# A change to a kernel

A Trainium2 kernel in Tile for eight cores. Each change is traced through the code before it is run; then its result is given, and at the end why.

## The inputs

From the reference program:

~~~python
D_MODEL = 1024
BATCH = 1
SEQ = 256
DEPTH = 2
N_MIXERS = 2
N_CONV_LAYERS = (DEPTH + 1) // 2
N_DELTA_LAYERS = DEPTH // 2
RMS_EPS = 1e-6
LN_EPS = 1e-5
CONV_WIDTH = 31
N_HEADS = 8
HEAD_DIM = D_MODEL // N_HEADS
KEY_DIM = N_HEADS * HEAD_DIM
VAL_DIM = N_HEADS * HEAD_DIM
QKV_DIM = 2 * KEY_DIM + VAL_DIM
N_DIRS = 2
IN_PROJ_DIM = QKV_DIM + VAL_DIM + 2 * N_DIRS * N_HEADS
SHORT_CONV = 5
CHUNK = 64
D_FF = ((8 * D_MODEL // 3 + 127) // 128) * 128
N_EXPERTS = 8
TOP_K = 2
D_FF_EXPERT = 7 * D_MODEL // 2
kernel_name = "hybrid_conformer_gdn_moe_encoder"
~~~

The reference program's inputs, by name, type and shape, before any split over the cores:

~~~text
x: bfloat16 [1, 256, 1024]
mix_norm: bfloat16 [2, 1024]
ffn_norm: bfloat16 [2, 1024]
cf_pw1_w: bfloat16 [1, 1024, 2048]
cf_pw1_b: bfloat16 [1, 2048]
cf_dw_w: bfloat16 [1, 31, 1024]
cf_dw_b: bfloat16 [1, 1024]
cf_ln_g: bfloat16 [1, 1024]
cf_ln_b: bfloat16 [1, 1024]
cf_pw2_w: bfloat16 [1, 1024, 1024]
cf_pw2_b: bfloat16 [1, 1024]
ffn_w_gate: bfloat16 [1, 1024, 2816]
ffn_w_up: bfloat16 [1, 1024, 2816]
ffn_w_down: bfloat16 [1, 2816, 1024]
gdn_w_in: bfloat16 [1, 1024, 4128]
gdn_conv_w: bfloat16 [1, 5, 3072]
gdn_a_log: bfloat16 [1, 2, 8]
gdn_dt_bias: bfloat16 [1, 2, 8]
gdn_o_norm: bfloat16 [1, 128]
gdn_w_out: bfloat16 [1, 1024, 1024]
moe_router: bfloat16 [1, 1024, 8]
moe_w_gate: bfloat16 [1, 8, 1024, 3584]
moe_w_up: bfloat16 [1, 8, 1024, 3584]
moe_w_down: bfloat16 [1, 8, 3584, 1024]
final_norm: bfloat16 [1024]
~~~

## The kernel

This version passes the check below. Parts that the changes do not touch are left out, as marked.

~~~python
import numpy as np
from concourse import mybir
import concourse.bass as bass
BF = mybir.dt.bfloat16
F32 = mybir.dt.float32
FR = mybir.dt.float32r
HF = mybir.dt.float16
AF = mybir.ActivationFunctionType
OP = mybir.AluOpType
AX = mybir.AxisListType
ALL8 = ("core_a", "core_b", "hbm")
G = [list(range(8))]
P = 128
# ... lines 14 to 27 left out
F32C = ("identf",)
FIRST = ("ident", "ones")
def _consts():
    p = np.arange(P)[:, None]
    f = np.arange(P)[None, :]
    mats = {
        "ident": (p == f),
        "ones": np.ones((P, P)),
        "identf": (p == f),
# ... lines 37 to 46 left out
    arr = [np.concatenate([np.asarray(mats[n], np.float32) for n in grp], axis=1)
# ... lines 48 to 57 left out
def kernel(tc, ins, outs):
    nc = tc.nc
    V, S, T, GP, SY = nc.vector, nc.scalar, nc.tensor, nc.gpsimd, nc.sync
# ... lines 61 to 66 left out
    es = ExitStack()
    with es:
        cp = es.enter_context(tc.sbuf_pool(name="cp", bufs=1))
        wl = es.enter_context(tc.sbuf_pool(name="wl", bufs=1))
        ac = es.enter_context(tc.sbuf_pool(name="ac", bufs=1))
        pp_cm = tc.psum_pool(name="pp", bufs=8)
        pp = pp_cm.__enter__()
        psum = {"pool": pp}
        mid_cm = tc.sbuf_pool(name="mid", bufs=1, side="right")
        mid = mid_cm.__enter__()
        early = tc.sbuf_pool(name="early", bufs=1)
        ew = early.__enter__()
        def dep(a, b, sync=True):
            tc.add_manual_dep(a.ins, b.ins.name,
                              mybir.DependencyInfo(mybir.DependencyClass.Sync if sync else mybir.DependencyClass.NoSync,
                                                   mybir.DependencyReason.DATA), reason="order")
        act = {"set": None, "last": None, "anchor": None}
        def table(name):
            if act["set"] == name:
                return
            ld = S.preload_act_table_set(name)
            if act["last"] is not None:
                dep(ld, act["last"], False)
            act.update(set=name, last=ld, anchor=ld)
        LNE, SIL = "natural_log_exp_and_others", "silu_and_others"
        def actf(name, **kw):
            table(name)
            i = S.activation(**kw)
            if act["anchor"] is not None:
                dep(i, act["last"], False)
            act["last"] = i
# ... lines 98 to 100 left out
        def bulk(fn, us):
            bulkq.append((fn, us))
        def issue(us, anchor):
            while bulkq and us > 0:
                fn, t = bulkq.pop(0)
                i = fn()
                if anchor is not None:
                    dep(i, anchor)
                us -= t
        def bank(name, dt=F32):
            return psum["pool"].tile([P, 512 if dt == F32 else 1024], dt, name=name, tag="b")
        wz = cp.tile([P, 512], BF, name="wz")
        V.memset(wz[:], 0.0)
        def keep_warm(n, after):
            ps = bank("warm")
            for _ in range(n):
                dep(T.matmul(ps[:], lhsT=wz[:, 0:P], rhs=wz[:], start=True, stop=True), after, False)
        def allgather(dst, src):
            with tc.collective(replica_groups=G, shared_outs=[dst], sems=1) as cc:
                (r,) = cc.sems
                cc.remote_dma_broadcast_einops(dst, src, remote_sem=r, repeat="R p f -> S p R f")
                cc.wait_inc(r, 16, acquire=[dst])
        def alltoall(dst, src):
            with tc.collective(replica_groups=G, shared_outs=[dst], sems=1) as cc:
                (r,) = cc.sems
                cc.remote_dma_broadcast_einops(dst, src, remote_sem=r, rearrange="R p S f -> S p R f")
                cc.wait_inc(r, 16, acquire=[dst])
        C = {}
        ctile = {}
        grp = ([n for n in names if n in F32C], FIRST, [n for n in names if n not in F32C + FIRST])
        def load_consts(w, eng):
            cst = cp.tile([P, len(grp[w]) * P], F32 if w == 0 else BF, name="cst%d" % w)
            eng.dma_start(out=cst[:], in_=cdram[w][:, :])
            for i, n in enumerate(grp[w]):
                C[n] = cst[:, i * P:(i + 1) * P]
        rows = cp.tile([P, P], BF, name="rows")
        V.memset(rows[:], 0.0)
        rows_a = cp.tile([33, P], BF, name="rows_a")
        rows_m = cp.tile([16, P], BF, name="rows_m")
        rows_n = cp.tile([24, P], BF, name="rows_n")
        def k8(ap):
            return ap.rearrange("l (k p) -> (l k) p", p=P)
        xs = ew.tile([32, 1024], BF, name="xs")
        SY.dma_start(out=xs[:], in_=ins["x"][0])
        load_consts(1, SY)
        SY.dma_start(out=rows_m[:], in_=k8(ins["mix_norm"][:, :]))
        SY.dma_start(out=rows_a[0:31, :], in_=ins["cf_dw_w"][0])
        GP.dma_start(out=rows[64:65, :], in_=ins["cf_dw_b"][:, :])
        GP.dma_start(out=rows[32:40, :], in_=k8(ins["cf_ln_g"][:, :]))
        GP.dma_start(out=rows[40:48, :], in_=k8(ins["cf_ln_b"][:, :]))
        GP.dma_start(out=rows[48:56, :], in_=k8(ins["cf_pw2_b"][:, :]))
        GP.dma_start(out=rows[113:114, :], in_=ins["gdn_o_norm"][:, :])
        pid = nc.partition_id()
# ... lines 154 to 160 stand in the diff
        selp = cp.tile([8, 4], HF, name="selp")
        SY.dma_start(out=selp[:], in_=sdram[:, bass.ds((pid % 2) * 4, 4)])
        iotah = cp.tile([P, 256], HF, name="iotah")
        SY.dma_start(out=iotah[:], in_=idram[:, :])
        rows3 = cp.tile([15, P], BF, name="rows3")
        for j in range(3):
            SY.dma_start(out=rows3[5 * j:5 * j + 5, :],
                         in_=ins["gdn_conv_w"][0][:, bass.ds(pid * P + j * 1024, P)])
        identb, onesb = C["ident"], C["ones"]
        cols = cp.tile([P, P], F32, name="cols")
        nrm = cp.tile([P, 40], F32, name="nrm")
        identh = cp.tile([P, P], HF, name="identh")
        ident256 = cp.tile([P, P], BF, name="ident256")
        onesm = cp.tile([P, P], BF, name="onesm")
        epsb = cp.tile([P, 4], F32, name="epsb")
        for i, v in enumerate((1024.0 * 1e-6, 1e-5, 1e-6, 1.0)):
            V.memset(epsb[:, i:i + 1], v)
        pw2 = ew.tile([P, 8, 1024], BF, name="pw2")
        pw2v = ins["cf_pw2_w"][0].rearrange("(k p) n -> p k n", p=P)
        fg = ew.tile([P, 8, 352], BF, name="fg")
        fu = ew.tile([P, 8, 352], BF, name="fu")
        fd = ew.tile([P, 3, 1024], BF, name="fd")
        FK = (128, 128, 96)
        win = mid.tile([P, 8, 4, P], BF, name="win")
        winv = ins["gdn_w_in"][0].rearrange("(k p) n -> p k n", p=P)
        wg = mid.tile([P, 8, 32], BF, name="wg")
        al = cp.tile([P, 2], BF, name="al")
        dtb = cp.tile([P, 2], BF, name="dtb")
        rt = cp.tile([P, 8, 8], BF, name="rt")
        wout = mid.tile([P, 8, 1024], BF, name="wout")
# ... lines 191 to 196 stand in the diff
            v = ins[n][0].rearrange("(k p) n -> p k n", p=P)
            for k in range(0, 8, 4):
                bulk(dma(t[:, k:k + 4, :], v[:, k:k + 4, :]), 1.1)
        for k in range(3):
            bulk(dma(fd[:FK[k], k, :], ins["ffn_w_down"][0, k * P:k * P + FK[k], :]), 0.75)
        bulk(dma(wg[:], winv[:, :, 4096:4128]), 0.2)
        bulk(dma(al[:], ins["gdn_a_log"][0].rearrange("d h -> (d h)").partition_broadcast(P)), 0.05)
        bulk(dma(dtb[:], ins["gdn_dt_bias"][0].rearrange("d h -> (d h)").partition_broadcast(P)), 0.05)
        bulk(dma(rt[:], ins["moe_router"][0].rearrange("(k p) e -> p k e", p=P)), 0.1)
        for w in (0, 2):
            cst = cp.tile([P, len(grp[w]) * P], F32 if w == 0 else BF, name="cst%d" % w)
            for i, n in enumerate(grp[w]):
                C[n] = cst[:, i * P:(i + 1) * P]
            bulk(dma(cst[:], cdram[w][:, :]), 0.6)
        for j in (1, 0, 2, 3):
            bulk(dma(win[:, :, j, :], winv[:, :, bass.ds(pid * P + j * 1024, P)]), 1.6)
        MW = {}
        def load_moe(pool, e, which, tag=None, into=None):
            name = "m%s%d" % (which, e)
            if which == "d":
                t = into or pool.tile([P, 7, 1024], BF, name=name, tag=tag or name)
                v = ins["moe_w_down"][0, e].rearrange("(k p) n -> p k n", p=P)
                pieces = [(dma(t[:, k:k + 2, :], v[:, k:k + 2, :]), 1.6) for k in (0, 2, 4)] + [(dma(t[:, 6, :], v[:, 6, :]), 0.8)]
            else:
                t = into or pool.tile([P, 8, 896], BF, name=name, tag=tag or name)
                v = ins["moe_w_gate" if which == "g" else "moe_w_up"][0, e].rearrange("(k p) n -> p k n", p=P)
                pieces = [(dma(t[:, k:k + 2, :], v[:, k:k + 2, :]), 1.4) for k in range(0, 8, 2)]
# ... lines 224 to 226 left out
        for k in range(0, 8, 2):
            bulk(dma(wout[:, k:k + 2, :], woutv[:, k:k + 2, :]), 1.6)
# ... lines 229 to 235 left out
        V.tensor_scalar(out=nrm[:, 0:16], in0=nrp[:, 0:16], scalar1=32.0, scalar2=None, op0=OP.mult)
# ... lines 237 to 243 left out
        def rms_stats(xt, tag):
            sq = ac.tile([P, 8, 32], BF, name="sq" + tag, tag="sq")
            S.activation(out=sq[:], in_=xt[:], func=AF.Square)
            ps = bank("st" + tag)
            for k in range(8):
                mm = T.matmul(ps[:, 0:32], lhsT=onesb[:], rhs=sq[:, k, :], start=(k == 0), stop=(k == 7))
            keep_warm(7, mm)
            r = ac.tile([P, 32], F32, name="r" + tag, tag="r")
            V_r(r[:], ps[:, 0:32], 0)
            return r
        last = {}
        def rmsnorm(xt, g0, tag, dt=HF):
            xg = ac.tile([P, 8, 32], F32, name="xg" + tag, tag="xg")
            V.tensor_tensor(out=xg[:], in0=xt[:], in1=nrm[:, g0:g0 + 8].unsqueeze(2).to_broadcast([P, 8, 32]), op=OP.mult)
            if tag == "0":
                V.tensor_copy(cols_a[:], nrp[:, 16:49])
            r = rms_stats(xt, tag)
            h = ac.tile([P, 8, 32], dt, name="h" + tag, tag="h")
            last["h"] = V.tensor_tensor(out=h[:], in0=xg[:], in1=r[:].unsqueeze(1).to_broadcast([P, 8, 32]), op=OP.mult)
            return h
        def gather_h(h, tag):
            ha = ac.tile([P, 8, 256], HF, name="ha" + tag, tag="ha", bufs=2)
            allgather(ha[:], h[:].rearrange("p a b -> p (a b)"))
            return ha[:].rearrange("p r (k t) -> p r k t", k=8)
        def hk(ha, k, t0=0, t1=8):
            return ha[:, t0:t1, k, :]
# ... lines 270 to 276 stand in the diff
        ba = ew.tile([P, 1], F32, name="ba")
        V.tensor_scalar(out=ba[:], in0=cols_a[:, 31:32], scalar1=2.0 ** -7, scalar2=None, op0=OP.mult)
        colp = bank("colp", BF)
        up = ew.tile([P, 256 + 30], HF, name="up")
        V.memset(up[:], 0.0)
        diag = ew.tile([P, 31, P], BF, name="diag")
        for k in range(31):
            if k % 5 < 3:
                dg = V.tensor_scalar(out=diag[:, k, :], in0=identb[:], scalar1=cols_a[:, k:k + 1], scalar2=None, op0=OP.mult)
                dep(dg, last["h"], False)
            else:
                S.activation(out=diag[:, k, :], in_=identb[:], func=AF.Copy, scale=cols_a[:, k:k + 1])
        pa, pbk = bank("pa"), bank("pbk")
        for k in range(8):
            mm = T.matmul(pbk[:, 0:256], lhsT=pw1[:, k, P:256], rhs=hk(ha, k), start=(k == 0), stop=(k == 7))
        for k in range(8):
            mm = T.matmul(pa[:, 0:256], lhsT=pw1[:, k, 0:P], rhs=hk(ha, k), start=(k == 0), stop=(k == 7))
        keep_warm(3, mm)
        table(SIL)
        sg = ew.tile([P, 256], F32, name="sg", tag="sg")
        actf(SIL, out=sg[:], in_=pbk[:, 0:256], func=AF.Tanh, bias=hb[:], scale=0.5)
        ua = ew.tile([P, 256], F32, name="ua", tag="cv")
        V.tensor_scalar(out=ua[:], in0=pa[:, 0:256], scalar1=2.0 ** -7, scalar2=ba[:], op0=OP.mult, op1=OP.add)
        upi = V.scalar_tensor_tensor(out=up[:, 15:271], in0=sg[:], scalar=1.0, in1=ua[:], op0=OP.add, op1=OP.mult)
        dep(T.transpose(colp[:, 0:P], rows[:], identb[:]), mm, False)
        T.transpose(colp[:, P:P + 24], rows_n[:], identb[0:24, 0:24])
        dep(V.tensor_copy(cols[:], colp[:, 0:P]), upi, False)
        V.tensor_scalar(out=nrm[:, 16:40], in0=colp[:, P:P + 24], scalar1=32.0, scalar2=None, op0=OP.mult)
        pc = bank("pc")
        for k in range(31):
            mm = T.matmul(pc[:, 0:256], lhsT=diag[:, k, :], rhs=up[:, k:k + 256], start=(k == 0), stop=(k == 30))
        keep_warm(6, mm)
# ... lines 309 to 313 left out
        issue(8, cvi)
        table(LNE)
        V.tensor_copy(cr[:, :, 0:32], crx[:])
        S.activation(out=cr[:, :, 32:64], in_=crx[:], func=AF.Square)
        pst = bank("pst")
        for k in range(8):
            mm = T.matmul(pst[:, 0:64], lhsT=onesm[:], rhs=cr[:, k, :], start=(k == 0), stop=(k == 7))
        keep_warm(8, mm)
        msq = ew.tile([P, 32], F32, name="msq")
        S.activation(out=msq[:], in_=pst[:, 0:32], func=AF.Square)
        var = ew.tile([P, 32], F32, name="var")
        V.tensor_tensor(out=var[:], in0=pst[:, 32:64], in1=msq[:], op=OP.subtract)
        V.tensor_scalar(out=var[:], in0=var[:], scalar1=0.0, scalar2=None, op0=OP.max)
# ... lines 327 to 334 left out
        V.tensor_tensor(out=ln[:], in0=crx[:], in1=b8(pst[:, 0:32]), op=OP.subtract)
        V.tensor_tensor(out=ln[:], in0=ln[:], in1=bt(cols[:, 32:40]), op=OP.mult)
        V.tensor_tensor(out=ln[:], in0=ln[:], in1=b8(rstd[:]), op=OP.mult)
        V.tensor_tensor(out=ln[:], in0=ln[:], in1=bt(cols[:, 40:48]), op=OP.add)
# ... lines 339 to 342 left out
        V.tensor_tensor(out=xb0[:], in0=x0[:], in1=bt(cols[:, 48:56]), op=OP.add)
        def sq_matmul(w, rhs_of_k, name, base, xn, scale=None):
            ps = bank(name)
            for m in range(8):
                for k in range(8):
                    mm = T.matmul(ps[:, m * 32:(m + 1) * 32], lhsT=w[:, k, m * P:(m + 1) * P], rhs=rhs_of_k(k), start=(k == 0), stop=(k == 7))
            keep_warm(2, mm)
            v = ps[:, 0:256].rearrange("p (m t) -> p m t", m=8)
            if scale is None:
# ... lines 352 to 364 left out
        ha = gather_h(h1, "1")
        issue(10, last["h"])
        hf = ew.tile([P, 3, 256], HF, name="hf")
        for m in range(3):
            M = FK[m]
            pg, pu = bank("pg%d" % m), bank("pu%d" % m)
            for k in range(8):
                mm = T.matmul(pg[:M, 0:256], lhsT=fg[:, k, m * P:m * P + M], rhs=hk(ha, k), start=(k == 0), stop=(k == 7))
            for k in range(8):
                T.matmul(pu[:M, 0:256], lhsT=fu[:, k, m * P:m * P + M], rhs=hk(ha, k), start=(k == 0), stop=(k == 7))
# ... lines 375 to 380 left out
        V.tensor_scalar(out=ident256[:], in0=identb[:], scalar1=256.0, scalar2=None, op0=OP.mult)
        V.tensor_copy(identh[:], identb[:])
        def reduce_send(banks_of, tag, pre, win_us, rcv=None):
            snd = ac.tile([P, 8, 8, 32], HF, name="snd" + tag, tag="ha", bufs=2)
            for d2 in range(4):
                ps = banks_of(d2)
                for j in range(2):
                    d = d2 * 2 + j
                    src = ps[:, j * 256:(j + 1) * 256].rearrange("p (s t) -> p s t", s=8)
                    if j:
                        sn = V.tensor_scalar(out=snd[:, :, d, :], in0=src, scalar1=pre, scalar2=None, op0=OP.mult)
                    else:
                        S.activation(out=snd[:, :, d, :], in_=src, func=AF.Copy, scale=pre)
            rcv = rcv or ac.tile([P, 8, 256], HF, name="rcv" + tag, tag="ha", bufs=2)
            alltoall(rcv[:], snd[:].rearrange("p s a b -> p s (a b)"))
            issue(win_us, sn)
            return rcv
        def reduce_sum(rcv, xprev, tag, xn=None):
            ps = bank("sum" + tag)
            for r in range(8):
                mm = T.matmul(ps[:, 0:256], lhsT=ident256[:], rhs=rcv[:, r, :], start=(r == 0), stop=(r == 7))
            keep_warm(2, mm)
            xn = xn or ac.tile([P, 8, 32], F32, name="xn" + tag, tag="xn", bufs=2)
            V.tensor_tensor(out=xn[:], in0=ps[:, 0:256].rearrange("p (a b) -> p a b", a=8), in1=xprev[:], op=OP.add)
            return xn
        fdn = [bank("fdn%d" % i) for i in range(4)]
        for ks in ((0, 1), (2,)):
            for d in range(8):
                for k in ks:
                    mm = T.matmul(fdn[d // 2][:, (d % 2) * 256:(d % 2 + 1) * 256], lhsT=fd[:FK[k], k, d * P:(d + 1) * P], rhs=hf[:FK[k], k, :],
                             start=(k == 0 and d % 2 == 0), stop=(k == 2), skip_group_check=True)
        keep_warm(9, mm)
        x2 = reduce_sum(reduce_send(lambda d2: fdn[d2], "f", 2.0 ** -2, 3), x1, "f")
        early.__exit__(None, None, None)
        wl2 = es.enter_context(tc.sbuf_pool(name="wl2", bufs=1))
        bulkq += load_moe(wl2, 2, "u")
        gdn_cm = tc.sbuf_pool(name="gdn", bufs=1, side="right")
        gd = gdn_cm.__enter__()
        h2 = rmsnorm(x2, 8, "2")
        ha = gather_h(h2, "2")
        issue(34, last["h"])
# ... lines 422 to 427 left out
        uf, ub = C["uf"], C["ub"]
# ... lines 429 to 431 left out
        V.tensor_copy(wsel[:], wg[:, :, bass.ds(pid, 4, step=8)])
# ... lines 433 to 435 left out
        def proj(w, name, m=P):
            ps = bank(name)
            r = []
            for k in range(8):
                r.append(T.matmul(ps[:m, 0:256], lhsT=w(k), rhs=hk(ha, k), start=(k == 0), stop=(k == 7)))
            return ps, r[0]
        gps4, first_mm = proj(lambda k: wsel[:, k, :], "gps4", 4)
        g4 = gd.tile([4, 256], F32, name="g4")
        S.copy(g4[:], gps4[:4, 0:256])
        gtps = bank("gtps")
        for c in range(2):
            T.transpose(gtps[:, c * 4:(c + 1) * 4], g4[:, c * P:(c + 1) * P], C["identf"][0:4, 0:4])
        kps, _ = proj(lambda k: win[:, k, 1, :], "kps")
# ... lines 449 to 451 left out
        V.tensor_tensor(out=ya[:], in0=gt[:, :, 2:4], in1=dtb[:].unsqueeze(1).to_broadcast([P, 2, 2]), op=OP.add)
        yn = gd.tile([P, 2, 2], F32, name="yn")
        V.scalar_tensor_tensor(out=yn[:], in0=ya[:], scalar=-1.0, in1=ya[:], op0=OP.mult, op1=OP.min)
# ... lines 455 to 459 left out
        V.scalar_tensor_tensor(out=ya[:], in0=ya[:], scalar=0.0, in1=yl[:], op0=OP.max, op1=OP.add)
        la = gd.tile([P, 2, 2], F32, name="la")
        V.scalar_tensor_tensor(out=la[:], in0=ya[:], scalar=-1.0, in1=ea[:].unsqueeze(1).to_broadcast([P, 2, 2]), op0=OP.mult, op1=OP.mult)
# ... lines 463 to 465 left out
        V.tensor_tensor(out=lal[:], in0=la[:], in1=lah[:], op=OP.subtract)
        cc = [gd.tile([P, 256], HF, name="cc%d" % j) for j in range(3)]
        def shortconv(j, ps):
            V.tensor_scalar(out=pd[j][:, 2:258], in0=ps[:, 0:256], scalar1=0.25, scalar2=None, op0=OP.mult)
# ... lines 470 to 472 left out
            th = gd.tile([P, 256], F32, name="th%d" % j, tag="th", bufs=2)
# ... lines 474 to 482 left out
        qps, _ = proj(lambda k: win[:, k, 0, :], "qps")
# ... lines 484 to 489 left out
        V.tensor_scalar(out=nb[:], in0=b4, scalar1=-0.5, scalar2=-0.5, op0=OP.mult, op1=OP.add)
# ... lines 491 to 502 left out
        V.tensor_scalar(out=ngc[:], in0=gc[:, 0:4], scalar1=-1.0, scalar2=None, op0=OP.mult)
        def gtile(name, tag=None, bufs=None):
            return gd.tile([P, 4, P], HF, name=name, tag=tag or name, **({"bufs": bufs} if bufs else {}))
# ... lines 506 to 508 left out
        for n, ms, et in (("a", ("maf", "mab"), e1), ("b", ("mbf", "mbb"), e2)):
            ps = bank("grow" + n)
            for p_, (d, c) in enumerate(POS):
                reg = ps[:, p_ * P:(p_ + 1) * P]
                for i, l in enumerate((lah, lal)):
                    T.matmul(reg, lhsT=l[:, c, d:d + 1].to_broadcast([P, P]), rhs=(uf, ub)[d], start=(i == 0), stop=False)
                T.matmul(reg, lhsT=identh[:], rhs=C[ms[d]], start=False, stop=True)
            if n == "a":
                sumsq(0, 1)
            for p_ in range(4):
                sy = SYS[p_]
                actf(EXT, out=et[:, p_, :], in_=ps[:, p_ * P:(p_ + 1) * P], func=AF.Exp, scale=-1.0 if n == "a" else 1.0,
                     bias=(gc if n == "a" else ngc)[:, sy:sy + 1])
        nbr = bank("nbr")
        for p_ in range(4):
            sy = SYS[p_]
            T.matmul(nbr[:, p_ * P:(p_ + 1) * P], lhsT=nbh[:, sy:sy + 1].to_broadcast([P, P]), rhs=identh[:], start=True, stop=True)
# ... lines 526 to 529 left out
        def l2norm(j, src):
            js = slice(2 * j, 2 * j + 2)
            V.tensor_scalar(out=ssv[:, js], in0=ssp[:, js], scalar1=0.25e-6, scalar2=None, op0=OP.add)
            GP.tensor_tensor(out=rr[:, js], in0=ssv[:, js], in1=mhalf[:, js], op=OP.pow)
            V.tensor_tensor(out=rh[:, js], in0=rr[:, js], in1=qsc[:, js], op=OP.mult)
            rbp = bank("rbp%d" % j)
            for c in range(2):
                T.matmul(rbp[:, c * P:(c + 1) * P], lhsT=rh[:, 2 * j + c:2 * j + c + 1].to_broadcast([P, P]), rhs=identh[:], start=True, stop=True)
# ... lines 538 to 549 left out
        V.tensor_tensor(out=e1d[:], in0=e1n[:], in1=bc4(C["b16x"]), op=OP.mult)
        V.tensor_tensor(out=e2n[:], in0=nbr[:].rearrange("p (s f) -> p s f", s=4), in1=e2[:], op=OP.mult)
        V.tensor_tensor(out=e2d[:], in0=e2n[:], in1=bc4(C["b16x"]), op=OP.mult)
        gkv = gmk[:, 0:256].rearrange("p (c f) -> p c f", c=2)
        id2 = identh[:].unsqueeze(1).to_broadcast([P, 2, P])
        def ht(name, h, w=P, tag="q", bufs=20):
            return gd.tile([P, 2, w], HF, name="%s%d" % (name, h), tag=tag, bufs=bufs)
        def mmh(name, h, eng, *terms, add=None):
            w = terms[0][1].shape[-1]
            ps = bank("p%s%d" % (name, h))
            for j in range(2):
                for i, (a, b) in enumerate(terms):
                    T.matmul(ps[:, j * w:(j + 1) * w], lhsT=identh[:] if a is None else a[:, j, :], rhs=b[:, j, :],
# ... lines 563 to 565 left out
            tf, pf = t[:].rearrange("p a b -> p (a b)"), ps[:, 0:n]
            if add is not None:
                V.tensor_tensor(out=tf, in0=pf, in1=add[:].rearrange("p a b -> p (a b)"), op=OP.add)
            elif eng == 1:
                S.copy(tf, pf)
# ... lines 571 to 576 left out
        for h in range(2):
            hs = slice(2 * h, 2 * h + 2)
            D.append(ht("D", h))
            V.tensor_tensor(out=D[h][:], in0=gkv, in1=e1d[:, hs, :], op=OP.mult)
            DT.append(ht("DT", h))
            V.tensor_tensor(out=DT[h][:], in0=gkv, in1=e2d[:, hs, :], op=OP.mult)
        gks = gd.tile([P, 2, P], HF, name="gks")
        S.copy(gks[:].rearrange("p a b -> p (a b)"), gmk[:, 0:256])
        D2 = both(lambda h: mmh("D2", h, 1, (DT[h], D[h])))
        D2T = both(lambda h: mmh("D2T", h, 0, (D[h], DT[h])))
        for h in range(2):
            TT1.append(ht("TT1", h))
            GP.tensor_tensor(out=TT1[h][:], in0=DT[h][:], in1=id2, op=OP.add)
# ... lines 590 to 594 left out
        vps, _ = proj(lambda k: win[:, k, 2, :], "vps")
        zps, _ = proj(lambda k: win[:, k, 3, :], "zps")
        shortconv(2, vps)
        zth = gd.tile([P, 256], F32, name="zth", tag="th", bufs=2)
# ... lines 599 to 603 left out
        for c in range(2):
            T.transpose(tp[:, c * P:(c + 1) * P], nq[:, c, 0, :], identh[:])
            T.transpose(tp[:, (2 + c) * P:(3 + c) * P], cc[2][:, c * P:(c + 1) * P], identh[:])
        D8 = both(lambda h: mmh("D8", h, 1, (D4T[h], D4[h])))
        TT3 = both(lambda h: mmh("TT3", h, 0, (D4[h], TT2[h]), add=TT2[h]))
        GP.tensor_tensor(out=e1o[:], in0=e1n[:], in1=bc4(C["n16"]), op=OP.mult)
        for h in range(2):
            MO.append(ht("MO", h))
            GP.tensor_tensor(out=MO[h][:], in0=gks[:], in1=e1o[:, 2 * h:2 * h + 2, :], op=OP.mult)
        bv = gd.tile([P, 4], F32, name="bv")
        V.tensor_scalar(out=bv[:], in0=b4, scalar1=1.0, scalar2=None, op0=OP.add)
# ... lines 615 to 617 left out
        V.tensor_tensor(out=glc[:], in0=gc[:, 4:6], in1=gc[:, 0:4:3], op=OP.subtract)
        actf(EXT, out=glc[:], in_=glc[:], func=AF.Exp)
        be = gd.tile([P, 2], F32, name="be")
        V.scalar_tensor_tensor(out=be[:], in0=nb[:, 1:3], scalar=-1.0, in1=ec[:], op0=OP.mult, op1=OP.mult)
        rx = [ht("rx", 0), ht("rx", 1, 256, "x", 3)]
        for p_, (d, c) in enumerate(POS):
            S.activation(out=rx[p_ // 2][:, c, 0:P], in_=tp[:, (2 + c) * P:(3 + c) * P], func=AF.Copy, scale=bv[:, SYS[p_]:SYS[p_] + 1])
        kd = gd.tile([P, 2, P], HF, name="kd")
        ktm = gd.tile([P, 2, P], HF, name="ktm")
        S.copy(ktm[:].rearrange("p a b -> p (a b)"), tp[:, 0:256])
        for c in range(2):
            GP.tensor_scalar(out=rx[1][:, c, P:256], in0=ktm[:, c, :], scalar1=be[:, 1 - c:2 - c], scalar2=None, op0=OP.mult)
        for d in range(2):
            GP.tensor_scalar(out=kd[:, d, :], in0=ktm[:, d, :], scalar1=glc[:, d:d + 1], scalar2=None, op0=OP.mult)
        V.scalar_tensor_tensor(out=zT[:], in0=zth[:], scalar=1.0, in1=zps[:, 0:256], op0=OP.add, op1=OP.mult)
        GP.tensor_scalar(out=zT[:], in0=zT[:], scalar1=cols[:, 113:114], scalar2=2.0 ** -7, op0=OP.mult, op1=OP.mult)
# ... lines 634 to 643 left out
        X = both(lambda h: mmh("X", h, 1 - h, (None, Y2[h]), (Q4T[h], Y2[h])))
# ... lines 645 to 649 left out
        for d in range(2):
            T.matmul(sps[:, d * P:(d + 1) * P], lhsT=kd[:, d, :], rhs=X[0][:, d, :], start=True, stop=True)
        for c in range(2):
            T.transpose(ktp[:, c * P:(c + 1) * P], X[1][:, c, P:256], identh[:])
# ... lines 654 to 656 left out
        S.copy(kcT[:].rearrange("p a b -> p (a b)"), ktp[:, 0:256])
# ... lines 658 to 661 left out
        V.tensor_tensor(out=un[:], in0=X[1][:, :, 0:P], in1=ups[:, 0:256].rearrange("p (c f) -> p c f", c=2), op=OP.subtract)
        pq = bank("pq")
        oq = gd.tile([P, 2, P], F32, name="oq")
        for c in range(2):
            d = 1 - c
            T.matmul(pq[:, c * P:(c + 1) * P], lhsT=nq[:, c, 1, :], rhs=st[:, d, :], start=True, stop=True)
            S.activation(out=oq[:, c, :], in_=pq[:, c * P:(c + 1) * P], func=AF.Copy, scale=ec[:, d:d + 1])
        po = bank("po")
        for c in range(2):
            reg = po[:, c * P:(c + 1) * P]
            T.matmul(reg, lhsT=pt[:, c, :], rhs=X[0][:, c, :], start=True, stop=False)
            T.matmul(reg, lhsT=pt[:, 2 + c, :], rhs=un[:, c, :], start=False, stop=True)
        oo = gd.tile([P, 2, P], F32, name="oo")
        ssq = gd.tile([P, 2], F32, name="ssq")
        junk = gd.tile([P, P], F32, name="junk")
        for c in range(2):
            V.tensor_tensor(out=oo[:, c, :], in0=po[:, c * P:(c + 1) * P], in1=oq[:, c, :], op=OP.add)
            S.activation(out=junk[:], in_=oo[:, c, :], func=AF.Square, accum_out=ssq[:, c:c + 1])
        V_r(ssq[:], ssq[:], 2, scale=1.0 / P)
        ob = gd.tile([P, 2, P], HF, name="ob")
        otp = bank("otp", HF)
        for c in range(2):
            V.tensor_scalar(out=ob[:, c, :], in0=oo[:, c, :], scalar1=ssq[:, c:c + 1], scalar2=None, op0=OP.mult)
            mm = T.transpose(otp[:, c * P:(c + 1) * P], ob[:, c, :], identh[:])
        keep_warm(4, mm)
        os_ = gd.tile([P, 8, 32], HF, name="os_")
        osi = V.tensor_tensor(out=os_[:].rearrange("p a b -> p (a b)"), in0=otp[:, 0:256], in1=zT[:], op=OP.mult)
        dep(V.tensor_copy(rtf[:], rt[:]), osi, False)
        orx = gd.tile([P, 8, 32], HF, name="orx")
        alltoall(orx[:], os_[:])
        issue(4, osi)
        x3 = ac.tile([P, 8, 32], F32, name="x3")
        sq_matmul(wout, lambda k: orx[:, k, :], "wo", x2, x3, 64.0)
        gdn_cm.__exit__(None, None, None)
# ... lines 696 to 701 stand in the diff
        S.activation(out=sq[:], in_=x3[:], func=AF.Square)
        st3 = bank("st3")
        for k in range(8):
            T.matmul(st3[:, 0:32], lhsT=onesb[:], rhs=sq[:, k, :], start=(k == 0), stop=(k == 7))
        r3 = ac.tile([P, 32], F32, name="r3", tag="r")
# ... lines 707 to 721 stand in the diff
        mx = ac.tile([32, 8], F32, name="mx")
        V.max(out=mx[:], in_=lps[:32, 0:8])
        nv1 = ac.tile([32, 1], F32, name="nv1")
        V.scalar_tensor_tensor(out=nv1[:], in0=mx[:, 0:1], scalar=-1.0, in1=rc[:], op0=OP.mult, op1=OP.mult)
        et = ac.tile([32, 2], F32, name="et")
        den = ac.tile([32, 1], F32, name="den")
        actf(LNE, out=et[:], in_=mx[:, 0:2], func=AF.Exp, bias=nv1[:], scale=rc[:], accum_out=den[:])
        eg = ac.tile([32, 8], F32, name="eg")
        actf(LNE, out=eg[:], in_=lps[:32, 0:8], func=AF.Exp, bias=nv1[:], scale=rc[:])
        V.reciprocal(den[:], den[:])
        gate = ac.tile([32, 8], F32, name="gate")
        V.scalar_tensor_tensor(out=gate[:], in0=lps[:32, 0:8], scalar=mx[:, 1:2], in1=eg[:], op0=OP.is_ge, op1=OP.mult)
        V.tensor_scalar(out=gate[:], in0=gate[:], scalar1=den[:], scalar2=None, op0=OP.mult)
        gtp = bank("gtp")
        T.transpose(gtp[:8, 0:32], gate[:], C["identf"][0:32, 0:32])
        gts = ac.tile([8, 32], HF, name="gts")
        gtsi = V.tensor_copy(gts[:], gtp[:8, 0:32])
        ha_t = ac.tile([P, 8, 256], HF, name="ha3", tag="ha", bufs=2)
        gT = late.tile([8, 8, 32], HF, name="gT")
        with tc.collective(replica_groups=G, shared_outs=[ha_t[:], gT[:]], sems=2) as cc:
            c0, c1 = cc.sems
            cc.remote_dma_broadcast_einops(ha_t[:], h3b[:].rearrange("p a b -> p (a b)"), remote_sem=c0, repeat="R p f -> S p R f")
            cc.remote_dma_broadcast_einops(gT[:], gts[:], remote_sem=c1, repeat="R p f -> S p R f")
            cc.wait_inc(c0, 16, acquire=[ha_t[:]])
# ... lines 746 to 771 stand in the diff
        T.matmul(cum[:, 4:8], lhsT=C["uf"], rhs=msk[:, 4:8], start=False, stop=True)
        T.matmul(cum[:, 8:12], lhsT=onesb, rhs=msk[:, 0:4], start=True, stop=False)
        T.matmul(cum[:, 8:12], lhsT=onesb, rhs=msk[:, 4:8], start=False, stop=True)
        posc = late.tile([P, 8], F32, name="posc")
        V.tensor_tensor(out=posc[:], in0=cum[:, 0:8], in1=msk[:], op=OP.mult)
        gtc = late.tile([P, 8], F32, name="gtc")
        S.copy(gtc[:], gtk[:, 0:8])
        def slots(e, o):
            sm = late.tile([P, 2, P], BF, name="sm%d%d" % (e, o), tag="sm%d" % e)
            for c in range(2):
                V.tensor_scalar(out=sm[:, c, :], in0=iotah[:, o * P:(o + 1) * P], scalar1=posc[:, c * 4 + e:c * 4 + e + 1], scalar2=None, op0=OP.is_equal)
            return sm
        def bank_o(o, t, name, dt=F32):
# ... lines 785 to 806 stand in the diff
        V.tensor_reduce(out=cn8[:], in_=mk8[:], op=OP.add, axis=AX.X)
        T.transpose(gtk[0:1, 16:24], cn8[:], C["identf"][0:8, 0:8])
        cnf = late.tile([1, 5], F32, name="cnf")
        V.tensor_scalar(out=cnf[:, 0:4], in0=cum[0:1, 8:12], scalar1=1.0, scalar2=128.0, op0=OP.max, op1=OP.min)
        V.tensor_reduce(out=cnf[:, 4:5], in_=gtk[0:1, 16:24], op=OP.max, axis=AX.X)
        cni = late.tile([1, 5], mybir.dt.int32, name="cni")
        V.tensor_copy(cni[:], cnf[:])
        _, nv = nc.values_load_multi_w_load_instructions(cni[0:1, 0:4], engines=[mybir.EngineType.PE], min_val=1, max_val=128,
                                                         skip_runtime_bounds_check_because="clamped to [1, 128] on DVE")
        regs = [T.shape_register(e) for e in range(4)]
        mvs = T.move_shape(regs, [[(1, n)] for n in nv])
        over = nc.values_load(cni[0:1, 4:5], min_val=0, max_val=256,
                              skip_runtime_bounds_check_because="a count of at most 256 tokens, only compared")
        def dyn(e, o, out, lhsT, rhs, **kw):
            if o == 0:
                i = T.matmul(out.shape_from_register(regs[e]), lhsT=lhsT, rhs=rhs.shape_from_register(regs[e]), **kw)
# ... lines 823 to 828 stand in the diff
            for c in range(2):
                col = slice(c * 4 + e, c * 4 + e + 1)
                V.tensor_scalar(out=sg_[:, c, :], in0=iotah[:, o * P:(o + 1) * P], scalar1=posc[:, col], scalar2=gtc[:, col], op0=OP.is_equal, op1=OP.mult)
                T.transpose(ps[:, c * P:(c + 1) * P], sg_[:, c, :], identh[:])
# ... lines 833 to 839 stand in the diff
                nm = min(2, 7 - m0_)
                pg = pgb[it % 2]
                for j, w in enumerate((g, u)):
                    for mm in range(nm):
                        for k in range(8):
                            dyn(e, o, pg[:, (2 * j + mm) * P:(2 * j + mm + 1) * P], w[:, k, (m0_ + mm) * P:(m0_ + mm + 1) * P], xw[:, k, :], start=(k == 0), stop=(k == 7))
                sl = late.tile([P, 256], F32, name="msl%d%d%d" % (e, o, m0_), tag="msl", bufs=2)
# ... lines 847 to 895 stand in the diff
            ys2, scm2 = [None] * 4, [None] * 4
            for e in (3, 1, 2, 0):
                if e == 0:
                    for w in "gud":
# ... lines 900 to 910 stand in the diff
        x4 = reduce_sum(rcvm, x3, "m")
        xgf = ac.tile([P, 8, 32], HF, name="xgf", tag="h")
        V.scalar_tensor_tensor(out=xgf[:], in0=x4[:], scalar=2.0 ** -6, in1=nrm[:, 32:40].unsqueeze(2).to_broadcast([P, 8, 32]), op0=OP.mult, op1=OP.mult)
        sq4 = ac.tile([P, 8, 32], BF, name="sq4", tag="sq")
        S.activation(out=sq4[:], in_=x4[:], func=AF.Square)
        opp = [bank("opp%d" % i, HF) for i in range(2)]
        for k in range(8):
            T.transpose(opp[k // 4][:32, (k % 4) * P:(k % 4 + 1) * P], xgf[:, k, :], identh[:])
        st4 = bank("st4")
        for k in range(8):
            T.matmul(st4[:32, 0:1], lhsT=sq4[:, k, :], rhs=onesb[:, 0:1], start=(k == 0), stop=(k == 7))
        r4 = ac.tile([32, 1], F32, name="r4")
        actf(LNE, out=r4[:], in_=st4[:32, 0:1], func=AF.Ln, bias=epsb[:32, 0:1])
        actf(LNE, out=r4[:], in_=r4[:], func=AF.Exp, scale=-0.5)
        r64 = ac.tile([32, 1], F32, name="r64")
        V.tensor_scalar(out=r64[:], in0=r4[:], scalar1=64.0, scalar2=None, op0=OP.mult)
        of = [ac.tile([32, 512], BF, name="of%d" % i) for i in range(2)]
        V.tensor_scalar(out=of[0][:], in0=opp[0][:32, 0:512], scalar1=r64[:], scalar2=None, op0=OP.mult)
        S.activation(out=of[1][:], in_=opp[1][:32, 0:512], func=AF.Copy, scale=r64[:])
        oa = [late.tile([32, 8, 512], BF, name="oa%d" % i, tag="oa%d" % i) for i in range(2)]
        with tc.collective(replica_groups=G, shared_outs=[oa[0][:], oa[1][:]], sems=2) as cc:
            for i in range(2):
                cc.remote_dma_broadcast_einops(oa[i][:], of[i][:], remote_sem=cc.sems[i], repeat="R p f -> S p R f")
            for i in range(2):
                cc.wait_inc(cc.sems[i], 16, acquire=[oa[i][:]])
        for i in range(2):
            SY.dma_start(out=out[0, :, i * 512:(i + 1) * 512].rearrange("(r t) d -> t r d", r=8), in_=oa[i][:])
~~~

## The check

Each version is built for the chip and then run in the instruction-level simulator with its race detector on. The run must end, and the outputs must be finite and agree with the reference within bounds. A version can fail by a data race, a semaphore race, a deadlock, NaN or inf, wrong values, a read of memory that it has not written, or a refusal by the build. The simulator fills memory that was never written with NaN and refuses most reads of bytes that still belong to an earlier tile. Tile gives a tile its slot at its first write; tiles of one tag take their slots in the order in which the code first writes them, while other ready work may be reordered; a deadlock over slots is found when the kernel is built.

## Change 1, to the kernel above

~~~diff
--- before.py
+++ after.py
@@ -154,7 +154,6 @@
         pw1 = ew.tile([P, 8, 256], BF, name="pw1")
         pw1v = ins["cf_pw1_w"][0].rearrange("(k p) n -> p k n", p=P)
         SY.dma_start(out=pw1[:, :, P:256], in_=pw1v[:, :, bass.ds(pid * P + 1024, P)])
-        SY.dma_start(out=pw1[:, :, 0:P], in_=pw1v[:, :, bass.ds(pid * P, P)])
         S.dma_start(out=rows_a[31:33, :], in_=ins["cf_pw1_b"][0].rearrange("(j c) -> j c", j=2)[:, bass.ds(pid * P, P)])
         SY.dma_start(out=rows_n[0:16, :], in_=k8(ins["ffn_norm"][:, :]))
         SY.dma_start(out=rows_n[16:24, :], in_=ins["final_norm"][:].rearrange("(k p) -> k p", p=P))
@@ -191,6 +190,7 @@
         woutv = ins["gdn_w_out"][0].rearrange("(k p) n -> p k n", p=P)
         def dma(out, in_):
             return lambda: SY.dma_start(out=out, in_=in_)
+        bulk(dma(pw1[:, :, 0:P], pw1v[:, :, bass.ds(pid * P, P)]), 1.5)
         for k in range(8):
             bulk(dma(pw2[:, k, :], pw2v[:, k, :]), 0.8)
         for (t, n) in ((fg, "ffn_w_gate"), (fu, "ffn_w_up")):
@@ -270,7 +270,7 @@
         h0 = rmsnorm(x0, 0, "0")
         table(SIL)
         ha = gather_h(h0, "0")
-        issue(9.5, last["h"])
+        issue(11, last["h"])
         V.tensor_scalar(out=onesm[:], in0=onesb[:], scalar1=2.0 ** -10, scalar2=None, op0=OP.mult)
         hb = ew.tile([P, 1], F32, name="hb")
         V.tensor_scalar(out=hb[:], in0=cols_a[:, 32:33], scalar1=0.5, scalar2=None, op0=OP.mult)
@@ -696,6 +696,11 @@
         mid_cm.__exit__(None, None, None)
         late = es.enter_context(tc.sbuf_pool(name="late", bufs=1))
         bulkq += load_moe(late, 2, "d")
+        pp_cm.__exit__(None, None, None)
+        pm = es.enter_context(tc.psum_pool(name="pm", bufs=1))
+        psum["pool"] = es.enter_context(tc.psum_pool(name="pb", bufs=4))
+        pgb = [pm.tile([P, 512], F32, name="pgb%d" % i) for i in range(2)]
+        ydb = [pm.tile([P, 512], F32, name="ydb%d" % i) for i in range(2)]
         xg = ac.tile([P, 8, 32], F32, name="xg3", tag="xg")
         V.tensor_tensor(out=xg[:], in0=x3[:], in1=nrm[:, 24:32].unsqueeze(2).to_broadcast([P, 8, 32]), op=OP.mult)
         sq = ac.tile([P, 8, 32], BF, name="sq3", tag="sq")
@@ -707,15 +712,14 @@
         V_r(r3[:], st3[:, 0:32], 0)
         h3b = ac.tile([P, 8, 32], HF, name="h3b")
         h3i = V.tensor_tensor(out=h3b[:], in0=xg[:], in1=r3[:].unsqueeze(1).to_broadcast([P, 8, 32]), op=OP.mult)
-        zz = late.tile([P, 512], BF, name="zz")
-        GP.memset(zz[:], 0.0)
         lps = bank("lps")
         for k in range(8):
             T.matmul(lps[:32, 0:8], lhsT=xg[:, k, :], rhs=rtf[:, k, :], start=(k == 0), stop=(k == 7))
         st3c = bank("st3c")
         for k in range(8):
             mm = T.matmul(st3c[:32, 0:1], lhsT=sq[:, k, :], rhs=onesb[:, 0:1], start=(k == 0), stop=(k == 7))
-        keep_warm(5, mm)
+        for t in pgb + ydb:
+            dep(T.matmul(t[:], lhsT=wz[:, 0:P], rhs=wz[:], start=True, stop=True), mm, False)
         rc = ac.tile([32, 1], F32, name="rc")
         actf(LNE, out=rc[:], in_=st3c[:32, 0:1], func=AF.Ln, bias=epsb[:32, 0:1])
         actf(LNE, out=rc[:], in_=rc[:], func=AF.Exp, scale=-0.5)
@@ -746,26 +750,29 @@
             cc.wait_inc(c1, 16, acquire=[gT[:]])
         ha = ha_t[:].rearrange("p r (k t) -> p r k t", k=8)
         issue(100, gtsi)
-        pp_cm.__exit__(None, None, None)
-        pm = es.enter_context(tc.psum_pool(name="pm", bufs=1))
-        psum["pool"] = es.enter_context(tc.psum_pool(name="pb", bufs=4))
-        pgb = [pm.tile([P, 512], F32, name="pgb%d" % i) for i in range(2)]
-        ydb = [pm.tile([P, 512], F32, name="ydb%d" % i) for i in range(2)]
-        for t in pgb + ydb:
-            T.matmul(t[:], lhsT=zz[:, 0:P], rhs=zz[:], start=True, stop=True)
+        def keep_warm_pg(n, after):
+            for _ in range(n):
+                dep(T.matmul(ydb[0][:], lhsT=wz[:, 0:P], rhs=wz[:], start=True, stop=True), after, False)
         hT = late.tile([P, 2, 1024], HF, name="hT")
+        halves = [t[:].bitcast(HF)[:, 0:512] for t in ydb + pgb]
+        gtk = bank("gtk")
+        msk = late.tile([P, 8], BF, name="msk")
         for c in range(2):
-            tps = bank("tps%d" % c, HF)
             for k in range(8):
                 for r in range(4):
-                    T.transpose(tps[r * 32:(r + 1) * 32, k * P:(k + 1) * P], ha[:, c * 4 + r, k, :], identh[:], tile_position=(0, r * 32))
-            V.tensor_copy(hT[:, c, 0:512], tps[:, 0:512])
-            S.copy(hT[:, c, 512:1024], tps[:, 512:1024])
-        gtk = bank("gtk")
-        for c in range(2):
-            T.matmul(gtk[:, c * 4:(c + 1) * 4], lhsT=gT[:, c * 4:(c + 1) * 4, :].rearrange("p a b -> p (a b)"), rhs=selp[:], start=True, stop=True)
-        msk = late.tile([P, 8], BF, name="msk")
-        V.tensor_scalar(out=msk[:], in0=gtk[:, 0:8], scalar1=0.0, scalar2=None, op0=OP.is_gt)
+                    i = T.transpose(halves[2 * c + k // 4][r * 32:(r + 1) * 32, (k % 4) * P:(k % 4 + 1) * P], ha[:, c * 4 + r, k, :], identh[:], tile_position=(0, r * 32))
+                    if c == 1 and k == 0:
+                        dep(i, gi, False)
+            if c == 0:
+                for c_ in range(2):
+                    gi = T.matmul(gtk[:, c_ * 4:(c_ + 1) * 4], lhsT=gT[:, c_ * 4:(c_ + 1) * 4, :].rearrange("p a b -> p (a b)"), rhs=selp[:], start=True, stop=True)
+                    dep(gi, i, False)
+                cp0 = V.tensor_copy(hT[:, c, 0:512], halves[0])
+                S.copy(hT[:, c, 512:1024], halves[1])
+                dep(V.tensor_scalar(out=msk[:], in0=gtk[:, 0:8], scalar1=0.0, scalar2=None, op0=OP.is_gt), cp0, False)
+            else:
+                V.tensor_copy(hT[:, c, 0:512], halves[2])
+                S.copy(hT[:, c, 512:1024], halves[3])
         cum = bank("cum")
         T.matmul(cum[:, 0:4], lhsT=C["uf"], rhs=msk[:, 0:4], start=True, stop=True)
         T.matmul(cum[:, 4:8], lhsT=onesb, rhs=msk[:, 0:4], start=True, stop=False)
@@ -785,22 +792,6 @@
             if o == 0:
                 return bank(name, dt)
             return t[:] if dt == F32 else t[:].bitcast(dt)
-        def gather_x(e, o, sm):
-            xw = late.tile([P, 8, P], BF, name="xw%d%d" % (e, o), tag="xw", bufs=2)
-            for hb_ in range(2):
-                ps = bank_o(o, ydb[hb_], "gx%d%d%d" % (e, o, hb_))
-                for kk in range(4):
-                    k = hb_ * 4 + kk
-                    for c in range(2):
-                        T.matmul(ps[:, kk * P:(kk + 1) * P], lhsT=hT[:, c, k * P:(k + 1) * P], rhs=sm[:, c, :], start=(c == 0), stop=(c == 1))
-                dst = xw[:, hb_ * 4:hb_ * 4 + 4, :].rearrange("p a b -> p (a b)")
-                if hb_:
-                    S.copy(dst, ps[:])
-                else:
-                    V.tensor_copy(dst, ps[:])
-            return xw
-        sms = [slots(e, 0) for e in range(2)]
-        xws = [gather_x(e, 0, sms[e]) for e in range(2)]
         cn8 = late.tile([8, 1], F32, name="cn8")
         mk8 = late.tile([8, 256], HF, name="mk8")
         V.tensor_scalar(out=mk8[:], in0=gT[:].rearrange("p a b -> p (a b)"), scalar1=0.0, scalar2=None, op0=OP.is_gt)
@@ -823,6 +814,22 @@
                 dep(i, mvs, False)
             else:
                 T.matmul(out, lhsT=lhsT, rhs=rhs, **kw)
+        def plain(e, o, out, lhsT, rhs, **kw):
+            T.matmul(out, lhsT=lhsT, rhs=rhs, **kw)
+        def gather_x(e, o, sm):
+            xw = late.tile([P, 8, P], BF, name="xw%d%d" % (e, o), tag="xw", bufs=2)
+            for hb_ in range(2):
+                ps = bank_o(o, ydb[hb_], "gx%d%d%d" % (e, o, hb_))
+                for kk in range(4):
+                    k = hb_ * 4 + kk
+                    for c in range(2):
+                        (dyn if e > 1 else plain)(e, o, ps[:, kk * P:(kk + 1) * P], hT[:, c, k * P:(k + 1) * P], sm[:, c, :], start=(c == 0), stop=(c == 1))
+                dst = xw[:, hb_ * 4:hb_ * 4 + 4, :].rearrange("p a b -> p (a b)")
+                if hb_:
+                    S.copy(dst, ps[:])
+                else:
+                    V.tensor_copy(dst, ps[:])
+            return xw
         def scatter_mat(e, o):
             sg_ = late.tile([P, 2, P], HF, name="sg%d%d" % (e, o), tag="sg", bufs=2)
             ps = bank_o(o, pgb[1], "sct%d%d" % (e, o), HF)
@@ -833,7 +840,7 @@
             m = late.tile([P, 256], HF, name="sc%d%d" % (e, o), tag="sc%d" % e)
             S.copy(m[:], ps[:, 0:256])
             return m
-        def expert_up(e, o, xw):
+        def expert_up(e, o, xw, mid_fn=None):
             g, u = MW[(e, 'g')], MW[(e, 'u')]
             hm = late.tile([P, 7, P], BF, name="hm%d%d" % (e, o), tag="hm", bufs=2)
             for it, m0_ in enumerate(range(0, 7, 2)):
@@ -847,49 +854,68 @@
                 actf(SIL, out=sl[:, 0:nm * P], in_=pg[:, 0:nm * P], func=AF.Silu)
                 V.scalar_tensor_tensor(out=hm[:, m0_:m0_ + nm, :].rearrange("p a b -> p (a b)"), in0=sl[:, 0:nm * P], scalar=2.0 ** -6,
                                        in1=pg[:, 256:256 + nm * P], op0=OP.mult, op1=OP.mult)
+                if it == 0 and mid_fn is not None:
+                    mid_fn()
             return hm
         def expert_down(e, o, hm):
             dn = MW[(e, 'd')]
             yT = late.tile([P, 8, P], HF, name="yT%d%d" % (e, o), tag="yT")
             for q in range(2):
-                for d4 in range(4):
-                    d = q * 4 + d4
-                    for m in range(7):
-                        dyn(e, o, ydb[q][:, d4 * P:(d4 + 1) * P], dn[:, m, d * P:(d + 1) * P], hm[:, m, :], start=(m == 0), stop=(m == 6))
+                for ms in ((range(6), range(6, 7)) if q == 0 else (range(7),)):
+                    for d4 in range(4):
+                        d = q * 4 + d4
+                        for m in ms:
+                            dyn(e, o, ydb[q][:, d4 * P:(d4 + 1) * P], dn[:, m, d * P:(d + 1) * P], hm[:, m, :],
+                                start=(m == 0 and (q == 1 or d4 == 0)), stop=(m == 6), skip_group_check=True)
                 dst = yT[:, q * 4:q * 4 + 4, :].rearrange("p a b -> p (a b)")
                 if q:
                     S.activation(out=dst, in_=ydb[q][:], func=AF.Copy, scale=0.25)
                 else:
                     V.tensor_scalar(out=dst, in0=ydb[q][:], scalar1=0.25, scalar2=None, op0=OP.mult)
+            return yT
+        def slot_major(e, o, yT):
             y = late.tile([P, 1024], HF, name="y%d%d" % (e, o), tag="y%d" % e)
-            ps = bank_o(o, pgb[0], "yp%d%d" % (e, o), HF)
+            if o == 0 and e < 3:
+                ps = [bank("yp%d%d" % (e, i), HF)[:, 0:512] for i in range(2)]
+            elif o == 0:
+                ps = [t[:].bitcast(HF)[:, 0:512] for t in pgb]
+            else:
+                ps = [pgb[0][:].bitcast(HF)[:, i * 512:(i + 1) * 512] for i in range(2)]
             for d in range(8):
-                T.transpose(ps[:, d * P:(d + 1) * P], yT[:, d, :], identh[:])
-            V.tensor_copy(y[:, 0:512], ps[:, 0:512])
-            S.copy(y[:, 512:1024], ps[:, 512:1024])
+                T.transpose(ps[d // 4][:, (d % 4) * P:(d % 4 + 1) * P], yT[:, d, :], identh[:])
+            V.tensor_copy(y[:, 0:512], ps[0])
+            S.copy(y[:, 512:1024], ps[1])
             return y
-        ys, scm = [], []
+        sms = [slots(e, 0) for e in range(2)]
+        xws = [gather_x(e, 0, sms[e]) for e in range(2)]
+        ys, scm, yTs = [], [], {}
         for e in range(4):
-            hm = expert_up(e, 0, xws[e])
+            hm = expert_up(e, 0, xws[e], (lambda: ys.append(slot_major(e - 1, 0, yTs[e - 1]))) if e else None)
             if e + 2 < 4:
                 sms.append(slots(e + 2, 0))
                 xws.append(gather_x(e + 2, 0, sms[e + 2]))
-            ys.append(expert_down(e, 0, hm))
-            scm.append(scatter_mat(e, 0))
+            if e >= 2:
+                for e_ in ((0, 1, 2) if e == 2 else (3,)):
+                    scm.append(scatter_mat(e_, 0))
+            yTs[e] = expert_down(e, 0, hm)
             if e == 0:
                 for w in "gud":
                     bulkq += load_moe(wl, 3, w, tag="m%s0" % w)
                 issue(100, None)
         table(LNE)
         moeps = [bank("mo%d" % i) for i in range(4)]
-        def combine(ys, scm, first):
-            for d in range(8):
-                for e in range(4):
+        def combine(ys, scm, ds, es, first=True):
+            for d in ds:
+                for e in es:
                     i = T.matmul(moeps[d // 2][:, (d % 2) * 256:(d % 2 + 1) * 256], lhsT=ys[e][:, d * P:(d + 1) * P], rhs=scm[e][:],
-                             start=(first and e == 0 and d % 2 == 0), stop=(e == 3), skip_group_check=True)
+                             start=(e == 0 and d % 2 == 0), stop=(e == 3), skip_group_check=True)
             return i
-        mmc = combine(ys, scm, True)
-        keep_warm(10, mmc)
+        combine(ys, scm, range(0, 5), range(3))
+        ys.append(slot_major(3, 0, yTs[3]))
+        combine(ys, scm, range(5, 6), range(3))
+        combine(ys, scm, range(0, 6), (3,))
+        mmc = combine(ys, scm, range(6, 8), range(4))
+        keep_warm_pg(8, mmc)
         rcvm = reduce_send(lambda d2: moeps[d2], "m", 1.0, 0)
         keep = dict(act)
         with tc.If(over > P):
@@ -900,11 +926,11 @@
                         for fn, _ in load_moe(wl, 0, w, into=MW[(3, w)]):
                             fn()
                 hm = expert_up(e, 1, gather_x(e, 1, slots(e, 1)))
-                ys2[e] = expert_down(e, 1, hm)
+                ys2[e] = slot_major(e, 1, expert_down(e, 1, hm))
                 scm2[e] = scatter_mat(e, 1)
             table(LNE)
             moeps = [bank("mp%d" % i) for i in range(4)]
-            combine(ys2, scm2, True)
+            combine(ys2, scm2, range(8), range(4))
             rcv2 = late.tile([P, 8, 256], HF, name="rcv2")
             reduce_sum(reduce_send(lambda d2: moeps[d2], "o", 1.0, 0, rcv2), x3, "o", x3)
         act.update(keep)
~~~

### Trace

1. Hunks in order.
 - `pw1[:, :, 0:P]` moves from a direct SY DMA to the head of `bulkq`, and `issue(9.5, ...)` becomes 11.
 - PSUM pool `pp` (8 banks) closes earlier. `pm` (pgb0/1, ydb0/1) and `pb` (tag "b", bufs 4) open before the router.
 - `zz` goes; `wz` feeds the four initialising matmuls, which replace `keep_warm(5, mm)`.
 - The `hT` transposes go through `halves` in ydb/pgb, with `gtk` and `msk` interleaved.
 - `gather_x` moves below `dyn` and uses `dyn` for e > 1.
 - `expert_up` gains `mid_fn`, `expert_down` splits its m loop, and `slot_major` is separate.
 - Scatter calls are regrouped. `combine` is split, and `keep_warm_pg` writes `ydb[0]`.
 - The overflow branch follows the new signatures.

2. Is `pw1[:, :, 0:P]` queued before `pa` reads it? The bulk call precedes the `pw2` entries. `issue(11, last["h"])` pops it first, costing 1.5, which leaves 9.5 as before. The `pa` matmuls stand below that line in the code, so the write is traced before the read. The other columns P:256 keep their DMA.

3. PSUM space: pm holds 4 banks of 2 KiB and pb holds 4, eight in all. Old `pp` tiles are out of use in the code by then: the last is `wo`, read into x3. `st3`, `lps`, `st3c`, `gtp` take four pb slots. `gtk` is the fifth and takes the slot of `st3`, whose reader is `r3`. `lps` is last read by `gate`, which precedes `gtp` and does not depend on `gtk`. No circle forms.

4. `wz` is written by `V.memset(wz[:], 0.0)` in `cp`, a pool open for the whole kernel. `lhsT=wz[:, 0:P], rhs=wz[:]` gives [128, 512] fp32 zeros, one bank each. pgb and ydb are thus fully written before any register-shaped use.

5. `halves`: `t[:].bitcast(HF)[:, 0:512]` is the first 1024 bytes of each bank. For c=0, k=0, r=0 the output is `halves[0][0:32, 0:128]`. For c=0, k=7, r=3 it is `halves[1][96:128, 384:512]`. For c=1, k=4 it is `halves[2*1+1]`, pgb[1]. The four r values are column tiles with row 0, in disjoint partitions, and every run is 128 two-byte elements on a 4-byte boundary, so pairs are aligned words. All 512 columns and 128 partitions are written before the copies. `gi` exists before `dep(i, gi, False)` is reached at c=1, and the edges go forward on one engine.

6. `gtk` columns 0:8 are written by two start=True matmuls into disjoint columns. The second clears only bits, not data, as the Trainium skill's page on PSUM states. `msk` reads them afterwards. `cn8`'s transpose writes 16:24 of row 0. No value is lost.

7. `expert_down`, q=0: start is true only at m=0, d4=0, clearing the whole bank's bits. d4=1..3 at m=0 find bits clear and overwrite, m=1..5 add, and then m=6 adds for each d4. q=1: every d4 starts at m=0 after the previous group is finished, so only bits of finished sums are cleared. The sums are right.

8. Does stale content in ydb past the count become dangerous? After the transposes, columns 0..255 hold fp16 pairs of normalised h read as fp32. An fp16 of about 5 (0x45xx) reads as a few thousand; times 0.25 it fits fp16. It is multiplied by scatter rows that are zero. This stays finite unless h passes roughly 16, which normalised rows should not do. The bytes belong to the same live tile `ydb`.

9. `gather_x` with `dyn`, e=2, o=0. `ps = bank_o(o, ydb[hb_], ...)` returns `bank(name, dt)` when o == 0, a fresh tag "b" tile and not ydb. `dyn` writes `out.shape_from_register(regs[e])`, with out = `ps[:, kk*P:(kk+1)*P]`. The register holds the count from `nv`, clamped to [1, 128]. With 256 tokens, top 2 of 8 experts, the mean is 64. At n = 64, kk=0 writes columns 0..63, kk=1 128..191, kk=2 256..319, kk=3 384..447. Columns 64..127, 192..255, 320..383 and 448..511 get nothing.

10. What reads them? `V.tensor_copy(dst, ps[:])` for hb_=0 and `S.copy(dst, ps[:])` for hb_=1 read all 512 columns. Does anything write the rest of the tile first? No memset and no plain matmul touches this tile. The initialising loop `for t in pgb + ydb` covers only the pm pool. For e=0,1 `plain` writes all 128 columns of each block, so those calls are sound.

11. Could the earlier full writes of pb banks save it? They belong to tiles such as `gx00` or `gx01`, whose slots were given back. On such a slot the unwritten columns of `gx200` still hold the earlier tile's bytes. The values would be finite and later register-shaped reads of `xw` would skip them, so numbers alone would survive. The simulator nonetheless refuses most reads of bytes that still belong to an earlier tile. Only counts of 128 or more for experts 2 and 3 on the core's side would fill the blocks. The previous form used full-width matmuls here, and every other register-shaped product lands in persistent pgb or ydb.

12. Remaining places. `mid_fn` runs inside its own iteration, so `e - 1` is right. `yT` of e-1 is read by `slot_major` before `expert_down(e)` first writes the one slot. `ys` reaches index 2 before `combine(..., range(3))`, index 3 after `slot_major(3, ...)`, which uses pgb halves and so needs no pb slot beside the four `mo` banks.

13. `combine`: d=0,2,4 start at e=0; d=1,3,5 do not and overwrite on clear bits; e=3 then adds for d=0..5; d=6,7 run whole. Each region receives four experts once. `keep_warm_pg` writes `ydb[0]` after its last copy, and a later overflow gather opens with start=True.

14. Weighing: the pools, transposes, accumulation and combine hold. The gather of expert 2 reads PSUM columns that its own tile never wrote, on every schedule, with ordinary routing counts. The forecast is a refused read of another tile's leftover bytes at the copy out of `gx200` or `gx201`.

Verdict before the run: it reads memory that it has not written, or goes out of bounds (chance of passing: 14 in 100).

### Result

The version read memory that it had not written, or went out of bounds.

~~~text
concourse.bass_interp.WorkerFailure: Worker process crashed during simulation: 1 (exit code 1), 2 (exit code 1), 3 (exit code 1), 4 (exit code 1), 5 (exit code 1), 6 (exit code 1), 7 (exit code 1), 8 (exit code 1)
Worker 1 raised RuntimeError: Attempt to read data for psum tensor gx200_1706 (id: 109) accessed memory that's potentially conflicting with
- gx000_1535 (line 111, id: 105)
(The other workers' errors are in this exception's `raised`, and on stderr.)
~~~

## Trying a fix

Steps 9 to 11 found this fault. In the message `gx200_1706` is expert 2's first gather bank, read by `V.tensor_copy(dst, ps[:])` past the register count; `gx000_1535` is the earlier tile whose bytes remain there. The repair supplies persistent banks, already fully written: `ydb`.

~~~diff
--- before.py
+++ after.py
@@ -820,5 +820,5 @@
             xw = late.tile([P, 8, P], BF, name="xw%d%d" % (e, o), tag="xw", bufs=2)
             for hb_ in range(2):
-                ps = bank_o(o, ydb[hb_], "gx%d%d%d" % (e, o, hb_))
+                ps = bank_o(o or int(e > 1), ydb[hb_], "gx%d%d%d" % (e, o, hb_))
                 for kk in range(4):
                     k = hb_ * 4 + kk
~~~

Experts 2 and 3 now gather into `ydb`, whose 512 columns the zero matmuls and transposes wrote, and between two `expert_down` calls the banks are free. Columns past the count reach `xw` as old finite values that `dyn` never reads. The pb pool loses four tiles, so slot pressure falls. The risks are a hidden second fault and old fp16 pairs read as fp32 in `ydb`: past about 9 in h, the copy into `yT` would overflow. Chance of passing: 80 in 100.

The patched version produced NaN or inf.

~~~text
concourse.bass_interp.WorkerFailure: Worker process crashed during simulation: 1 (exit code 1), 2 (exit code 1), 3 (exit code 1), 4 (exit code 1), 5 (exit code 1), 6 (exit code 1), 7 (exit code 1), 8 (exit code 1)
Worker 1 raised bass_rust.NonfiniteError: yp00_1835 has 2986 nonfinite elements, 4.5562744140625%
(The other workers' errors are in this exception's `raised`, and on stderr.)
~~~

### A second try, on top of the first

The first fault is gone: `gx200` is no longer reported, and one that it hid shows. In the message 2986 is 4.556% of 65536, that is 128 by 512, the view `ps[0]` that `V.tensor_copy(y[:, 0:512], ps[0])` reads in `slot_major(0)`. It holds the transposed `yT` of `ydb[0]`. The change puts `halves` over `t[:].bitcast(HF)`, so `ydb` holds fp16 pairs of h in fp32 columns 0 to 255. `expert_down(0)` writes only the counted columns, then copies all 512 times 0.25 into fp16. An odd-column h of 9 (0x4880) reads as 262144, and a quarter of that is 65536, past fp16. Overflow from these pairs is likely the source; how far h ranges rests on left-out lines. Repair: finite small contents in both `ydb` banks before `expert_down`. `pgb` has the pairs only under the gate; the up half stays zero, so nothing is needed there.

~~~diff
--- before.py
+++ after.py
@@ -774,4 +774,6 @@
                 V.tensor_copy(hT[:, c, 0:512], halves[2])
                 S.copy(hT[:, c, 512:1024], halves[3])
+        for t in ydb:
+            T.matmul(t[:], lhsT=wz[:, 0:P], rhs=wz[:], start=True, stop=True)
         cum = bank("cum")
         T.matmul(cum[:, 0:4], lhsT=C["uf"], rhs=msk[:, 0:4], start=True, stop=True)
~~~

Both `ydb` banks are zeroed once the copies into `hT` have read them, so the columns past any count hold zeros, gathered rows or earlier expert sums, all small enough for fp16. Tile orders the matmuls after those copies, and no pb slot is added. The main doubt is the source: if counted columns overflow, or h lies well below 9, the same message returns. A third fault in the regrouped combine could also still be hidden. Chance of passing: 77 in 100.

The patched version passed the check.

The pass confirms that old contents of `ydb` were the source and cures both faults; the patched version was not run on a chip. It costs two zero matmuls and the separate banks of experts 2 and 3: their gathers now share `ydb` with `expert_down`. The range of h stays a guess at left-out lines. "the up half stays zero" is too wide: `expert_up` writes it up to the counts, and only columns past every count so far stay zero.

## Why change 1 failed

Two rules decide the case. The first comes from the check's description: most reads of bytes that still belong to an earlier tile are refused, and the copy out of `gx200` is such a read. Before the change the gathers wrote every column of their banks at full width. The leftovers there would be finite gather sums, and later `dyn` reads of `xw` stop at the count, so by the code that fault would likely not harm a chip.

The second fault was hidden behind it. A bank read at full width after a counted write must also hold contents that survive the read's arithmetic: an infinity times a zero scatter weight is NaN. Before the change the `zz` matmuls filled `ydb` with zeros and the transposes went to `tps` banks. The change laid the transposes over `ydb` after its zero matmuls. By the code a chip would likely turn these infinities into NaN in `combine` too (not run).

The trace in hindsight. The forecast was right about the first fault, and steps 9 to 11 decided it. It missed the second: step 14 let the transposes through on the strength of step 8.

Step 8 is false in "unless h passes roughly 16". The limit is about 9, since a quarter of 262144 is 65536 and fp16 ends at 65504. Its zero scatter rows give no shelter either, because an infinity times zero is NaN. The run after the first try met nonfinite values, and they went once `ydb` was zeroed after the transposes. By that arithmetic some values of h pass about 9 in these inputs; whether any passes 16 is not shown.

Step 11 is false in "tiles such as `gx00` or `gx01`". The failing version's format has three digits, giving gx000 and gx001, and the message names the first.

The first result shows no count as such, but by the code it needs one below 128 for expert 2. It could not test step 8, because that run stopped earlier; the patched version's pass bears out that old contents of `ydb` were the source, while the limit of about 9 rests on the arithmetic.

To carry over. When a matmul becomes register-shaped, check that every full-width read of its output meets a tile whose remaining columns were already written under that same tile, and that what they hold, read in the new dtype, stays finite through every scale and cast up to the product that is meant to discard it.
